# A change to a kernel

A Trainium2 kernel in raw Bass. Each change is traced through the code before it is run; then its result is given, and at the end why.

## The inputs

From the reference program:

~~~python
D_MODEL = 1024
BATCH = 1
SEQ = 256
DEPTH = 1
MEM_LEN = 256
ROPE_THETA = 500000.0
EPS = 1e-6
NEG = -1e30
Q_BLOCK = 128
N_BRANCH = 3
BRANCH_WIDTH = 512
A_HEADS = 8
A_HEAD_DIM = 64
A_ROT = A_HEAD_DIM // 4
IDX_HEADS = 8
IDX_DIM = 64
IDX_ROT = IDX_DIM // 4
TOPK_MAX = 256
B_HEADS = 8
B_NOPE = 64
B_ROPE = 32
B_VDIM = 64
B_QK = B_NOPE + B_ROPE
B_Q_RANK = 384
B_KV_RANK = 256
M_HEADS = 4
M_HEAD_DIM = 128
SPLITS = (
    A_HEADS * A_HEAD_DIM,
    A_HEADS * A_HEAD_DIM,
    A_HEADS * A_HEAD_DIM,
    IDX_HEADS * IDX_DIM,
    IDX_DIM,
    IDX_HEADS,
    BRANCH_WIDTH,
    B_Q_RANK,
    B_KV_RANK,
    B_ROPE,
    BRANCH_WIDTH,
    M_HEADS * M_HEAD_DIM,
    BRANCH_WIDTH,
    N_BRANCH * D_MODEL,
)
D_IN = (4 * A_HEADS * A_HEAD_DIM + IDX_DIM + IDX_HEADS + BRANCH_WIDTH
        + B_Q_RANK + B_KV_RANK + B_ROPE + BRANCH_WIDTH
        + M_HEADS * M_HEAD_DIM + BRANCH_WIDTH + N_BRANCH * D_MODEL)
CHUNK = 64
DA_HEADS = 4
DA_QK_DIM = D_MODEL // 16
def setup_inputs(seed=0):
    out = dict(first_inputs(seed))
    for name, value in second_inputs(seed + 1).items():
        if name != "x":
            out[name + "_2"] = value
    return out
def setup_inputs(seed=0):
    import zlib
    import numpy as np
    out = dict(_drawn_inputs(seed))
    spreads = {}
    factors = {'g_qn_a': 4.446,
     'g_kn_a': 7.616,
     'g_cq': 5.809,
     'g_ckv': 5.054,
     'g_qn_b': 5.232,
     'g_kn_b': 5.168,
     'g_mem': 8.0,
     'g_qn_m': 6.777,
     'g_kn_m': 7.871,
     'da_out_norm_2': 2.77,
     'norm_cross_2': 8.0,
     'norm_mem_2': 4.029,
     'cross_q_norm_2': 8.0,
     'cross_k_norm_2': 5.317,
     'b_group_2': 28.64,
     'b_expert_2': 29.377,
     'gla_out_norm_2': 4.15,
     'norm_ffn_2': 8.0}
    for name, (base, spread) in spreads.items():
        noise = np.random.default_rng([zlib.crc32(name.encode()), seed]).standard_normal(out[name].shape)
        drawn = base * np.exp(spread * noise) if base else spread * noise
        out[name] = __import__('jax').numpy.asarray(drawn.astype(out[name].dtype))
    for name, factor in factors.items():
        out[name] = (out[name] * factor).astype(out[name].dtype)
    return out
~~~

## The kernel

This version passes the check below. Parts that the changes do not touch are left out, as marked.

~~~python
import math
from contextlib import ExitStack
import numpy as np
import concourse.bass as bass
from concourse import mybir
F32 = mybir.dt.float32
I32 = mybir.dt.int32
BF16 = mybir.dt.bfloat16
U32 = mybir.dt.uint32
ALU = mybir.AluOpType
ACT = mybir.ActivationFunctionType
AX_X = mybir.AxisListType.X
P = 128
D = 1024
S = 256
TT = S // P
KD = D // P
EPS = 1e-6
NEG = -1e30
TAKEN = -3e38
# ... lines 21 to 23 left out
N_EXPERTS = 32
# ... lines 25 to 27 left out
GROUP = 4
CAP = 128 // GROUP
GROUPS = N_EXPERTS // GROUP
LAM_INIT = 0.8 - 0.6 * math.exp(0.0)
RSQRT_SEED = float(0x5F3759DF)
SLOT = KD * 512
RING = 4
# ... lines 35 to 41 stand in the diff
    with ctx:
        def sb(name, cols, dt=F32, parts=P):
            return ctx.enter_context(nc.sbuf_tensor(name, [parts, cols], dt))
        def sem(name):
            return ctx.enter_context(nc.semaphore(name))
# ... lines 47 to 49 left out
        ZT = BIG1[:, 0:3072]
        PT = BIG1[:, 3072:4096]
        X = BIG1[:, 4096:6144]
# ... lines 53 to 56 left out
        XT = BIG2[:, 3328:5376]
        R1 = sb("R1", TT * D)
        R2 = sb("R2", KD * S)
        R4 = sb("R4", 1536)
        R5 = sb("R5", 4096)
        SQE = sb("SQE", SLOT)
        ident = sb("ident", P)
# ... lines 64 to 74 stand in the diff
        GB = sb("GB", GB_N)
        pos_i = sb("pos_i", TT, I32)
        trig = PJ[:, 7936:8128]
        iota_i = trig[:, 0:64].bitcast(I32)
# ... lines 79 to 85 stand in the diff
        GR = EX[0:GC_N, 512:640]
        ROT = PT[:, 0:512]
# ... lines 88 to 90 left out
        RS = sb("RS", 32)
        SMALL = sb("SMALL", 80)
        FLAG = sb("FLAG", 1, I32)
        slots = [ring[:, i * SLOT:(i + 1) * SLOT] for i in range(RING)] + [PJ[:, 0:SLOT], PJ[:, SLOT:2 * SLOT]]
        def v2(t, n=D):
            return t[:, 0:TT * n].rearrange("p (t n) -> p t n", t=TT)
        def kt(ap, k):
            return ap.rearrange("p (k s) -> p k s", k=k)
        X3, R1v, R3v = v2(X), v2(R1), v2(R3)
        ZTv = v2(ZT)
        XT3, R2T = kt(XT[:, :], KD), kt(R2[:, :], KD)
# ... lines 102 to 109 left out
        KT4 = kt(R5[:, 2048:3072], 4)
        KIT = R5[:, 2048:2304]
# ... lines 112 to 118 stand in the diff
        KEN = PJ[:, 6656:7680].rearrange("p (c n d) -> p c n d", c=2, n=4)
        ATT = R5[:, 3072:4096].rearrange("p (t h q) -> p t h q", t=TT, h=4)
# ... lines 121 to 134 left out
        def rt(c, *dims):
            n = int(np.prod(dims))
            ap = RT[:, c:c + n]
# ... lines 138 to 149 stand in the diff
        M_pick, M_gpick = (R3[:, 768 + i * 256:1024 + i * 256].rearrange("p (t n) -> p t n", t=TT) for i in range(2))
        spare = [R5[:, :], SQE[:, :], BIG2[:, 1280:5376], BIG1[:, 2048:6144]]
        OUT = v2(R1)
        ACC = [ctx.enter_context(nc.psum_tensor(f"ACC{i}", [P, 1024], F32)) for i in range(2)]
        AUX = [ctx.enter_context(nc.psum_tensor(f"AUX{i}", [P, 512], F32)) for i in range(4)]
# ... lines 155 to 161 left out
        consts_ready = sem("consts_ready")
# ... lines 163 to 169 left out
        rows_squared = sem("rows_squared")
        mem_scaled = sem("mem_scaled")
        rows_normed = sem("rows_normed")
# ... lines 173 to 187 left out
        decay_a = sem("decay_a")
        decay_e = sem("decay_e")
# ... lines 190 to 204 stand in the diff
        moe_input = sem("moe_input")
        moe_gate = sem("moe_gate")
# ... lines 207 to 228 left out
        router_landed = sem("router_landed")
# ... lines 230 to 281 left out
        def slot_of(name):
            c = chunk_at[name]
            width = chunks[c][1]
            k = SLOT // width
            return slots[c % RING][:, 0:k * width].rearrange("p (k n) -> p k n", k=k)
        acc_no, aux_no, aux_uses, last_job = {}, {}, [0] * 4, {}
        def wait_full(eng, key):
            if key in acc_no:
                n = acc_no[key]
                eng.wait_ge(acc_full[n % 2], n // 2 + 1)
                return ACC[n % 2]
            b, n = aux_no[key]
            eng.wait_ge(aux_full[b], n + 1)
            return AUX[b]
        def wait_drained(eng, key):
            if key in acc_no:
                n = acc_no[key]
                eng.wait_ge(acc_free[n % 2], n // 2 + 1)
            else:
                b, n = aux_no[key]
                eng.wait_ge(aux_free[b], n + 1)
        def free_sem(key):
            return acc_free[acc_no[key] % 2] if key in acc_no else aux_free[aux_no[key][0]]
# ... lines 305 to 312 left out
        first_unit, n_units = {}, 0
# ... lines 314 to 322 left out
        jobs = {}
        for t in range(TT):
# ... lines 325 to 334 left out
            jobs["km", t] = [R1v[:, t, 128 * j:128 * j + 128] for j in range(4)]
            jobs["dq", t] = [DQ[:, t, 128 * j:128 * j + 128] for j in range(4)]
# ... lines 337 to 343 stand in the diff
        for t in range(TT):
            jobs["mix", t, 0] = [MIXA[:, t, 128 * j:128 * j + 128] for j in range(4)]
            jobs["mix", t, 1] = [MIXG[:, t, 128 * j:128 * j + 128] for j in range(4)]
# ... lines 347 to 358 stand in the diff
                  (GF[:, :], A["norm_ffn_2"][0].rearrange("(p k) -> p k", k=KD))]
# ... lines 360 to 368 left out
        def _(pe):
            def acc(key):
                n = len(acc_no)
                acc_no[key] = n
                if n >= 2:
                    pe.wait_ge(acc_free[n % 2], n // 2)
                return ACC[n % 2], acc_full[n % 2]
            def aux(b, key):
                n = aux_uses[b]
                aux_uses[b] += 1
                aux_no[key] = (b, n)
                if n:
                    pe.wait_ge(aux_free[b], n)
                return AUX[b], aux_full[b]
            def wait_chunk(name):
                c = chunk_at[name]
                pe.wait_ge(slot_landed[c % RING], landed_value[c])
            def project(name, lhs, k=KD, a=0, width=512, key=None, between=None):
                wait_chunk(name)
                bank, full = acc(key or name)
# ... lines 389 to 427 left out
            def turn(b, key):
                bank, full = aux(b, key)
                for j, src in enumerate(jobs[key]):
                    mm = nc.tensor.transpose(bank[0:src.shape[1], j * P:(j + 1) * P], src, ident[:, :])
                mm.then_inc(full, 1)
            def turn_rows(name, n, tiles=range(TT), spread=2):
                for t in tiles:
                    pe.wait_ge(rows_normed, 2 * n + t + 1)
                    for g in range(2):
                        turn(spread * t + g, (name, t, g))
            def wait_turned(name, tiles=range(TT)):
                for t in tiles:
                    for g in range(2):
                        wait_drained(pe, (name, t, g))
# ... lines 442 to 662 left out
            for t in range(TT):
                bank, full = aux(3, ("gla", t))
                for h in range(4):
# ... lines 666 to 668 left out
                    for c in range(2):
                        if 2 * t + c:
                            mm = nc.tensor.matmul(bank[64 * c:64 * c + 64, h * P:(h + 1) * P],
                                                  QLZ[:, h, t * P + 64 * c:t * P + 64 * c + 64],
                                                  ST[:, 2 * t + c - 1, h // 2, :], start=False, stop=(c == 1),
                                                  skip_group_check=True)
# ... lines 675 to 710 left out
            for t in range(TT):
                for g in range(2):
                    turn(2 * t + g, ("xk", t, g))
# ... lines 714 to 770 stand in the diff
                return stream[n % STREAM]
# ... lines 772 to 792 stand in the diff
                mm.then_inc(moe_turned, 1)
# ... lines 794 to 798 left out
                w = [kt(wait_weights(g, 2, e), 4) for e in range(GROUP)]
# ... lines 800 to 806 left out
                for h in range(2):
                    pe.wait_ge(moe_out[h], g + 1)
                    for t in range(TT):
                        nc.tensor.matmul(ACC[t][:, h * 512:(h + 1) * 512], M_place[:, t * P:(t + 1) * P],
                                         M_o[:, h * 512:(h + 1) * 512], start=False, stop=False, skip_group_check=True)
# ... lines 812 to 823 stand in the diff
                with pe.Fori(0, N_EXPERTS) as e:
                    for s in range(3):
                        pe.wait_ge(all_landed[s], e * 16 + 16)
                    for t in range(TT):
# ... lines 828 to 839 left out
                        for k in range(4):
                            for h in range(2):
                                mm = nc.tensor.matmul(ACC[t][:, h * 512:(h + 1) * 512], M_hidt[:, k, :],
                                                      all_down[:, k, h * 512:(h + 1) * 512], start=False, stop=False,
                                                      skip_group_check=True)
                        mm.then_inc(all_added, 1)
            for t in range(TT):
                for h in range(2):
                    mm = nc.tensor.matmul(ACC[t][:, h * 512:(h + 1) * 512], zeros[:, 0:64].bitcast(BF16),
                                          causal[:, :].bitcast(BF16), start=False, stop=True, skip_group_check=True)
            mm.then_inc(y_done, 1)
        @block.sync
        def _(sp):
            sp.dma_start(R1v, rows(A["mem"])).then_inc(mem_landed, 16)
            for dst, src in gains:
                sp.dma_start(dst, src).then_inc(gains_landed, 16)
            for c, (name, width, parts) in enumerate(chunks):
                if c >= RING:
                    wait_full(sp, last_job[chunks[c - RING][0]])
                for first, src in parts:
                    k, n = src.shape[1], src.shape[2]
                    dst = slot_of(name)[:, 0:k, first:first + n]
                    sp.dma_start(dst, src).then_inc(slot_landed[c % RING], 16)
                if c == 0:
                    sp.dma_start(X3, rows(A["x"])).then_inc(x_landed, 16)
                if c == RING - 1:
                    for dst, src in small:
                        sp.dma_start(dst, src, allow_slow_non_contiguous=dst.dtype == I32).then_inc(small_landed, 16)
                if name == "wout0":
                    wait_full(sp, ("merged", 1, 1))
                    wait_full(sp, ("merged", 1, 0))
# ... lines 871 to 878 stand in the diff
                        n = load_no(g, kind, e)
                        if n in (2, 3):
                            wait_full(sp, last_job[f"wcq{n - 2}"])
                        elif n == 4:
# ... lines 883 to 891 stand in the diff
                        sp.dma_start(stream[n % STREAM], w[g * GROUP + e].rearrange("(p k) n -> p (k n)", p=P)).then_inc(
                            moe_landed[n % STREAM], 16)
            sp.wait_ge(flag_ready, 1)
            fullest = sp.value_load(FLAG[0:1, 0:1])
            with sp.If(fullest > CAP):
                sp.wait_ge(moe_down, GROUPS)
                for w, dst, landed in ((WG, all_gates[0], 0), (WU, all_gates[1], 1), (WD, all_down, 2)):
                    sp.dma_start(dst, w[0].rearrange("(p k) n -> p k n", p=P)).then_inc(all_landed[landed], 16)
# ... lines 900 to 911 left out
        def _(pool):
            steps = [0]
            def link(ins):
                steps[0] += 1
                ins.then_inc(pool_steps, 1)
                pool.wait_ge(pool_steps, steps[0])
# ... lines 918 to 920 left out
            g.memset(past[:, :], 1.0)
# ... lines 922 to 927 stand in the diff
            link(g.iota(iota_i[:, :], pattern=[[1, 64]], base=0, channel_multiplier=0))
            g.tensor_copy(iota[:, :], iota_i[:, :])
            g.affine_select(out=ident[:, :], in_=ident[:, :], compare_op=ALU.not_equal, fill=1.0, base=0,
# ... lines 931 to 935 left out
            g.affine_select(out=future[:, :], in_=future[:, :], compare_op=ALU.is_gt, fill=0.0, base=0,
                            pattern=[[-1, P]], channel_multiplier=1)
# ... lines 938 to 946 stand in the diff
                tab = [trig[:, c + 16 * t:c + 16 * t + 16].rearrange("p (d s) -> p d s", s=step)[:, :, 0]
                       .unsqueeze(1).unsqueeze(1).broadcast_to([P, groups, 2, half]) for c in (160, 128)]
# ... lines 949 to 986 left out
            g.memset(causal[0:64, 192:256], NEG).then_inc(pads_cleared, 1)
# ... lines 988 to 991 left out
            pool.wait_ge(decay_e, 1)
# ... lines 993 to 998 stand in the diff
            steps = [0]
            def link(ins):
                steps[0] += 1
                ins.then_inc(act_steps, 1)
                act.wait_ge(act_steps, steps[0])
            def square_rows(n, src, junk, ready, tiles=range(TT)):
                for r in ready:
                    wait_drained(act, r) if r in acc_no else act.wait_ge(*r)
                for t in tiles:
                    last = a_.activation(junk[:, t, :], src[:, t, :], ACT.Square, scale=D ** -0.5,
                                         accum_out=SMALL[:, 64 + t:65 + t])
                last.then_inc(rows_squared, 1)
# ... lines 1011 to 1023 left out
            def drain_turned(key, dst, n, rows_=P):
                t = key[1]
                drain(key, [(dst[0:rows_, :, t * P:(t + 1) * P],
                             lambda b: b[0:rows_, 0:n * P].rearrange("p (k q) -> p k q", k=n))])
# ... lines 1028 to 1199 left out
            for t in range(TT):
# ... lines 1201 to 1205 left out
                if t:
                    for k in range(TT):
                        for h in range(2):
                            drain_turned(("xk", k, h), CK8[:, 4 * h:4 * h + 4, :], 4)
# ... lines 1210 to 1217 stand in the diff
                act.wait_ge(moe_gate, g + 1)
                a_.activation(M_gated, AUX[2][:, :], ACT.Tanh, scale=0.5).then_inc(moe_tanh, 1)
                act.wait_ge(moe_picks_turned, g + 1)
                a_.activation(M_place, AUX[3][:, 0:256], ACT.Copy).then_inc(moe_picks_t, 1)
                act.wait_ge(moe_down, g + 1)
                for h in range(2):
                    a_.activation(M_o[:, h * 512:(h + 1) * 512], AUX[2 + h][:, :], ACT.Copy).then_inc(moe_out[h], 1)
            act.wait_ge(flag_ready, 1)
            fullest = act.value_load(FLAG[0:1, 0:1])
            with act.If(fullest > CAP):
                with act.Fori(0, N_EXPERTS * TT) as u:
                    act.wait_ge(all_gate, u + 1)
                    a_.activation(M_gated, AUX[0][:, :], ACT.Tanh, scale=0.5).then_inc(all_tanh, 1)
            act.wait_ge(y_done, 1)
            a_.activation(OUT[:, 1, :], ACC[1][:, :], ACT.Copy).then_inc(out_ready2, 1)
        @block.vector
        def _(dve):
            v = nc.vector
            steps = [0]
            def link(ins):
# ... lines 1238 to 1244 stand in the diff
                seed = v.tensor_scalar(y.bitcast(I32), NWI[:, 0:n], -1.0, RSQRT_SEED, ALU.mult, ALU.add)
                if n > 1:
                    link(seed)
                if n == 1:
                    link(v.tensor_scalar(a, x, -0.5, None, ALU.mult))
                for k in range(3):
                    if n == 1:
                        link(v.scalar_tensor_tensor(out=b, in0=y, scalar=y, in1=a, op0=ALU.mult, op1=ALU.mult))
# ... lines 1253 to 1260 stand in the diff
                for t in range(TT):
                    v.tensor_scalar(dst[:, t, :], src[:, t, :], RS[:, t:t + 1], None, ALU.mult).then_inc(rows_normed, 1)
            def norm_tile(t, src, dst, squared):
                dve.wait_ge(rows_squared, squared)
                rsqrt(1, SMALL[:, 64 + t:65 + t])
                v.tensor_scalar(dst[:, t, :], src[:, t, :], RS[:, 0:1], None, ALU.mult).then_inc(rows_normed, 1)
            def drain_rows(name, dst, gain, tiles=range(TT), table=GC):
                for t in tiles:
                    for h in range(2):
                        key = (name, t, h)
                        bank = wait_full(dve, key)
                        v.tensor_tensor(dst[:, 4 * h:4 * h + 4, t * P:(t + 1) * P],
                                        bank[:, :].rearrange("p (k q) -> p k q", k=4),
                                        table[:, gain + 4 * h:gain + 4 * h + 4].unsqueeze(2).broadcast_to([P, 4, P]),
                                        ALU.mult).then_inc(free_sem(key), 1)
# ... lines 1276 to 1293 left out
            def hv(ap, h):
                return ap.rearrange("p (h w) -> p h w", h=h)
# ... lines 1296 to 1309 left out
                ins.then_inc(free_sem(("S", u)), 1)
# ... lines 1311 to 1326 left out
                free = free_sem(("O", u))
# ... lines 1328 to 1582 left out
            def apply_cross(T, gain, drained=None):
                def go():
                    if drained:
                        wait_drained(dve, drained)
                    for h in range(T.shape[1] // 256):
                        head = T[:, 256 * h:256 * h + 256]
# ... lines 1589 to 1593 left out
            def add_tile(key, t):
                bank = wait_full(dve, (key, t))
                v.tensor_tensor(X3[:, t, :], bank[:, :], X3[:, t, :], ALU.add).then_inc(free_sem((key, t)), 1)
                wait_drained(dve, (key, t))
            for t in range(TT):
                add_tile("wo", t)
                norm_tile(t, X3, ZTv, 6 + t)
                drain_rows("x2", XT3, GC_CROSS, [t])
            for t in range(TT):
                for h in range(2):
# ... lines 1604 to 1677 stand in the diff
                picks(M_gpick, 0, g)
# ... lines 1679 to 1741 left out
~~~

## The check

Each version is built for the chip and then run in the instruction-level simulator with its race detector on. The run must end, and the outputs must be finite and agree with the reference within bounds. A version can fail by a data race, a semaphore race, a deadlock, NaN or inf, wrong values, a read of memory that it has not written, or a refusal by the build. The simulator fills memory that was never written with NaN and refuses most reads of bytes that still belong to an earlier tile.

## Change 1, to the kernel above

~~~diff
--- before.py
+++ after.py
@@ -35,7 +35,7 @@
 STREAM = 10
 IN_QA, IN_KI, IN_ZA, IN_CQ, IN_CKV, IN_ZB, IN_QM, IN_ZM, IN_GATES = 0, 2048, 2120, 2632, 3016, 3304, 3816, 4328, 4840
 PJ_QA, PJ_KA, PJ_VA, PJ_QI, PJ_KI, PJ_WI, PJ_CKV, PJ_KR, PJ_CQ, PJ_QM, PJ_W = 0, 512, 1024, 1536, 2048, 2112, 2120, 2376, 2408, 2792, 3304
-GC_NORM, GC_MEM, GC_MIX, GC_CROSS, GC_MEM2, GC_CQ, GC_CKV, GC_GATEB, GC_N = 0, 8, 16, 24, 32, 40, 43, 45, 47
+GC_NORM, GC_MEM, GC_MIX, GC_CROSS, GC_MEM2, GC_CQ, GC_CKV, GC_GATEB, GC_FFN, GC_N = 0, 8, 16, 24, 32, 40, 43, 45, 47, 55
 GB_A, GB_B, GB_M, GB_DA, GB_DAO, GB_GLAO, GB_X, GB_ROUTE, GB_LAM, GB_N = 0, 128, 320, 576, 704, 832, 960, 1472, 1508, 1764
 def two_block_layer(nc, A, out):
     ctx = ExitStack()
@@ -64,11 +64,11 @@
         causal = sb("causal", S)
         past = sb("past", P)
         future = sb("future", P)
-        before = sb("before", P)
+        before = sb("before", P, BF16)
+        ones_h = sb("ones_h", P, BF16)
         ones = sb("ones", P)
         zeros = sb("zeros", P)
         iota = sb("iota", 64)
-        pref = sb("pref", 16)
         freq = sb("freq", 16)
         GC = sb("GC", GC_N)
         GF = sb("GF", KD)
@@ -79,7 +79,7 @@
         GW = PJ[0:16, 7680:7936]
         GRT = R4[0:16, 0:S]
         WR = R4[:, 0:KD * 36]
-        RT = R4[:, 512:1056]
+        RT = R4[:, 512:1184]
         SQ = SQE[:, 0:2048]
         SME = SQE[:, 2048:4096]
         SM, EX = SME[:, 0:1024], SME[:, 1024:2048]
@@ -112,7 +112,6 @@
         QBT, KBT = kt(R5[:, 0:2048], 8), kt(R5[:, 2048:4096], 8)
         QMT, KMT = kt(R5[:, 0:1024], 4), kt(R5[:, 1024:2048], 4)
         IX3, SEL3 = v2(IX, S), v2(SEL, S)
-        R_sel = RT[:, 0:64].rearrange("p (t n) -> p t n", t=TT)
         DQ, DK, DV, GV, GG = (PJ[:, i * 1024:(i + 1) * 1024].rearrange("p (t n) -> p t n", t=TT) for i in range(5))
         KNZ, KPZ, QLZ = (kt(ZT[:, i * 1024:(i + 1) * 1024], 4) for i in range(3))
         QP, QN, KE = (kt(PJ[:, 5120 + i * 512:5632 + i * 512], 2) for i in range(3))
@@ -138,12 +137,14 @@
             if len(dims) == 2:
                 return ap.rearrange("p (t n) -> p t n", t=dims[0])
             return ap.rearrange("p (t g j) -> p t g j", t=dims[0], g=dims[1]) if len(dims) == 3 else ap
-        R_log, R_m, R_m1, R_m2 = rt(64, TT, 36), rt(136, TT), rt(138, TT), rt(140, TT)
-        R_w4, R_gs, R_w8, R_el = rt(144, TT, 4), rt(152, TT, 4), rt(160, TT, 8), rt(176, TT, 8)
-        R_s1, R_s2, R_big = rt(192, TT, 8), rt(208, TT, 8), rt(224, TT, 4, 8)
-        R_dif, R_dif4, R_dif2 = RT[:, 288:298], rt(288, TT, 4), rt(296, TT)
-        R_exp, R_exp4, R_exp2 = RT[:, 300:310], rt(300, TT, 4), rt(308, TT)
-        R_gate, R_rank, R_over = rt(320, TT, 34), rt(400, TT, 34), rt(480, TT, 32)
+        R_log, R_left, R_open = rt(0, TT, 40), rt(80, TT, 8), rt(96, TT, 4)
+        R_top, R_first, R_two = rt(104, TT, 8), rt(120, TT, 8), rt(136, TT, 8)
+        R_le, R_rest, R_rank = rt(152, TT, 32), rt(216, TT, 32), rt(280, TT, 32)
+        R_dif, R_exp = rt(344, TT, 37), rt(418, TT, 37)
+        R_den, R_full = rt(492, TT), rt(494, 1)
+        R_gate, R_over = rt(496, TT, 32), rt(560, TT, 32)
+        SELH = rt(624, TT, 16).bitcast(BF16)
+        R_rs = SMALL[:, 76:78]
         M_xt = kt(R1[:, 0:1024], KD)
         M_o, M_gated, M_hid = R2[:, 0:1024], R2[:, 1024:1536], R2[:, 1536:2048]
         M_hidt, M_place = kt(R3[:, 0:512], 4), R3[:, 512:768]
@@ -190,15 +191,19 @@
         gla_products = sem("gla_products")
         gla_padded = sem("gla_padded")
         mix_ready = sem("mix_ready")
-        route_work = sem("route_work")
+        router_scaled = sem("router_scaled")
         route_exp = sem("route_exp")
+        rows_out = sem("rows_out")
+        x3_squared = sem("x3_squared")
+        x3_scale = sem("x3_scale")
+        rows_scaled = sem("rows_scaled")
+        x3_summed = sem("x3_summed")
         route_ready = sem("route_ready")
-        rank_ready = sem("rank_ready")
         flag_ready = sem("flag_ready")
         dve_steps = sem("dve_steps")
         act_steps = sem("act_steps")
         pool_steps = sem("pool_steps")
-        x_in_sum = sem("x_in_sum")
+        x3_done = sem("x3_done")
         moe_landed = [sem(f"moe_landed{i}") for i in range(STREAM)]
         moe_picks = sem("moe_picks")
         moe_gathered = sem("moe_gathered")
@@ -337,7 +342,7 @@
             jobs["dk", t] = [DK[:, t, 128 * j:128 * j + 128] for j in range(4)]
             for g in range(2):
                 for name, view in (("mem", R1v), ("x0", ZTv), ("merged", R1v), ("mem2", R3v), ("x1", ZTv),
-                                   ("x2", ZTv), ("x3", ZTv), ("xq", v2(R2)), ("xk", R1v)):
+                                   ("x2", ZTv), ("x3", X3), ("all", ZTv), ("xq", v2(R2)), ("xk", R1v)):
                     jobs[name, t, g] = [view[:, t, 512 * g + 128 * j:512 * g + 128 * j + 128] for j in range(4)]
         MIXA = R4[:, 0:1024].rearrange("p (t n) -> p t n", t=TT)
         MIXG = GG
@@ -347,12 +352,12 @@
         gains = [(GR[r:r + n, :], A[name][0].rearrange("(k p) -> k p", p=P)) for name, r, n in (
             ("g_norm", GC_NORM, 8), ("g_mem", GC_MEM, 8), ("norm_mix_2", GC_MIX, 8), ("norm_cross_2", GC_CROSS, 8),
             ("norm_mem_2", GC_MEM2, 8), ("g_cq", GC_CQ, 3), ("g_ckv", GC_CKV, 2),
-            ("gla_gate_b_2", GC_GATEB, 2))]
+            ("gla_gate_b_2", GC_GATEB, 2), ("norm_ffn_2", GC_FFN, 8))]
         small = [(GB[:, c:c + n], A[name][0:1, :].broadcast_to([P, n])) for name, c, n in (
             ("g_qn_a", GB_A, 64), ("g_kn_a", GB_A + 64, 64), ("g_qn_b", GB_B, 96), ("g_kn_b", GB_B + 96, 96),
             ("g_qn_m", GB_M, 128), ("g_kn_m", GB_M + 128, 128), ("da_q_norm_2", GB_DA, 64), ("da_k_norm_2", GB_DA + 64, 64),
             ("da_out_norm_2", GB_DAO, 128), ("gla_out_norm_2", GB_GLAO, 128), ("cross_q_norm_2", GB_X, 256),
-            ("cross_k_norm_2", GB_X + 256, 256), ("b_group_2", GB_ROUTE, 4), ("b_expert_2", GB_ROUTE + 4, 32),
+            ("cross_k_norm_2", GB_X + 256, 256), ("b_expert_2", GB_ROUTE, 32), ("b_group_2", GB_ROUTE + 32, 4),
             ("lambda_q1_2", GB_LAM, 64), ("lambda_k1_2", GB_LAM + 64, 64), ("lambda_q2_2", GB_LAM + 128, 64),
             ("lambda_k2_2", GB_LAM + 192, 64))]
         small += [(pos_i[:, :], A["positions"][0].rearrange("(t p) -> p t", p=P)), (GW[:, :], A["gla_gate_w_2"][0]),
@@ -714,57 +719,84 @@
             turn_queries(1)
             wait_turned("xq")
             wait_turned("xk")
-            attend("C", 0, 4)
-            for t in range(TT):
-                bank, full = acc(("wco", t))
-                for head in range(4):
-                    if t == 0:
-                        if head < 3:
-                            attend("C", 4 + head, 5 + head)
-                        wait_drained(pe, ("O", first_unit["C"] + head))
-                    elif head == 2:
-                        turn_rows("x3", 4, [0])
-                    for h in range(2):
-                        wait_chunk(f"wco{h}")
-                        for i in (2 * head, 2 * head + 1):
-                            mm = nc.tensor.matmul(bank[:, h * 512:(h + 1) * 512], XT3[:, i, t * P:(t + 1) * P],
-                                                  slot_of(f"wco{h}")[:, i, :], start=(i == 0), stop=(i == KD - 1),
-                                                  skip_group_check=True)
+            def start_sum(t):
+                for h in range(2):
+                    wait_drained(pe, ("wcq", t, h))
+                for h in range(2):
+                    nc.tensor.matmul(ACC[t][:, h * 512:(h + 1) * 512], ident[:, :], X3[:, t, h * 512:(h + 1) * 512],
+                                     start=True, stop=False, skip_group_check=True)
+            WR3 = WR[:, :].rearrange("p (k n) -> p k n", k=KD)
+            def add_wco(t, h, ks):
+                wait_chunk(f"wco{h}")
+                for i in ks:
+                    mm = nc.tensor.matmul(ACC[t][:, h * 512:(h + 1) * 512], XT3[:, i, t * P:(t + 1) * P],
+                                          slot_of(f"wco{h}")[:, i, :], start=False, stop=False, skip_group_check=True)
+                return mm
+            def turn_x3(b, t, h):
+                pe.wait_ge(rows_out, 2 * t + h + 1)
+                turn(b, ("x3", t, h))
+            def score_experts(t):
+                bank, full = aux(3, ("router", t))
+                for i in range(KD):
+                    if i % 4 == 0:
+                        wait_drained(pe, ("x3", t, i // 4))
+                    mm = nc.tensor.matmul(bank[:, 0:36], R2T[:, i, t * P:(t + 1) * P], WR3[:, i, :],
+                                          start=(i == 0), stop=(i == KD - 1))
                 mm.then_inc(full, 1)
-            for h in range(2):
-                last_job[f"wco{h}"] = ("wco", 1)
-            pe.wait_ge(router_landed, 32)
-            bank, full = aux(2, "router")
-            WR3 = WR[:, :].rearrange("p (k n) -> p k n", k=KD)
-            def start_sum(t):
-                wait_drained(pe, ("wco", t))
-                for h in range(2):
-                    mm = nc.tensor.matmul(ACC[t][:, h * 512:(h + 1) * 512], ident[:, :], X3[:, t, h * 512:(h + 1) * 512],
-                                          start=True, stop=False, skip_group_check=True)
-                return mm
-            for t in range(TT):
+            def count_before(t):
+                pe.wait_ge(route_ready, t + 1)
+                bank, full = aux(3, ("ranks", t))
+                mm = nc.tensor.matmul(bank[:, 0:32], before[:, :], SELH[:, t, :], start=True, stop=(t == 0))
                 if t:
-                    start_sum(0)
-                    turn_rows("x3", 4, [1], spread=0)
-                wait_turned("x3", [t])
-                for i in range(KD):
-                    mm = nc.tensor.matmul(bank[:, 36 * t:36 * t + 36], XT3[:, i, t * P:(t + 1) * P], WR3[:, i, :],
-                                          start=(i == 0), stop=(i == KD - 1))
-            mm.then_inc(full, 1)
-            start_sum(1).then_inc(x_in_sum, 1)
-            pe.wait_ge(route_ready, 1)
-            bank, full = aux(1, "ranks")
-            nc.tensor.matmul(bank[:, 0:32], before[:, :], R_sel[:, 0, :], start=True, stop=True)
-            nc.tensor.matmul(bank[:, 32:64], before[:, :], R_sel[:, 1, :], start=True, stop=False)
-            nc.tensor.matmul(bank[:, 32:64], ones[:, :], R_sel[:, 0, :], start=False, stop=True)
-            nc.tensor.matmul(bank[:, 64:96], ones[:, :], R_sel[:, 0, :], start=True, stop=False)
-            nc.tensor.matmul(bank[:, 64:96], ones[:, :], R_sel[:, 1, :], start=False, stop=True).then_inc(full, 1)
-            def gather():
+                    mm = nc.tensor.matmul(bank[:, 0:32], ones_h[:, :], SELH[:, 0, :], start=False, stop=True)
+                mm.then_inc(full, 1)
+            def gather(t):
+                for k in range(KD):
+                    mm = nc.tensor.matmul(AUX[k // 4][:, (k % 4) * P:(k % 4 + 1) * P], ZTv[:, t, k * P:(k + 1) * P],
+                                          M_pick[:, t, :], start=(t == 0), stop=(t == TT - 1), skip_group_check=True)
+                    if t and k % 4 == 3:
+                        mm.then_inc(moe_gathered, 1)
+            def gather_next(g):
                 for k in range(KD):
                     for t in range(TT):
                         mm = nc.tensor.matmul(AUX[k // 4][:, (k % 4) * P:(k % 4 + 1) * P], ZTv[:, t, k * P:(k + 1) * P],
                                               M_pick[:, t, :], start=(t == 0), stop=(t == TT - 1))
-                mm.then_inc(moe_gathered, 1)
+                    if k % 4 == 3:
+                        mm.then_inc(moe_gathered, 1)
+            start_sum(0)
+            attend("C", 0, 2)
+            start_sum(1)
+            attend("C", 2, 4)
+            for head in range(4):
+                if head < 3:
+                    attend("C", 4 + head, 5 + head)
+                wait_drained(pe, ("O", first_unit["C"] + head))
+                for h in range(2):
+                    mm = add_wco(0, h, (2 * head, 2 * head + 1))
+            mm.then_inc(x3_done, 1)
+            add_wco(1, 0, range(0, 4))
+            turn_x3(0, 0, 0)
+            turn_x3(1, 0, 1)
+            add_wco(1, 0, range(4, KD)).then_inc(x3_done, 1)
+            pe.wait_ge(router_scaled, 1)
+            score_experts(0)
+            add_wco(1, 1, range(0, 4))
+            turn_x3(2, 1, 0)
+            add_wco(1, 1, range(4, KD)).then_inc(x3_done, 1)
+            count_before(0)
+            turn_x3(2, 1, 1)
+            score_experts(1)
+            pe.wait_ge(moe_picks, 1)
+            pe.wait_ge(rows_scaled, 1)
+            gather(0)
+            count_before(1)
+            pe.wait_ge(rows_scaled, 2)
+            pe.wait_ge(moe_picks, 2)
+            gather(1)
+            wait_drained(pe, ("ranks", 1))
+            bank, full = aux(3, "totals")
+            nc.tensor.matmul(bank[:, 0:32], ones_h[:, :], SELH[:, 0, :], start=True, stop=False)
+            nc.tensor.matmul(bank[:, 0:32], ones_h[:, :], SELH[:, 1, :], start=False, stop=True).then_inc(full, 1)
             def wait_weights(g, kind, e):
                 n = load_no(g, kind, e)
                 pe.wait_ge(moe_landed[n % STREAM], 16 * (n // STREAM + 1))
@@ -772,21 +804,20 @@
             def expert_rows(bank, g, kind, done):
                 w = [kt(wait_weights(g, kind, e), KD) for e in range(GROUP)]
                 for k in range(KD):
+                    if k % 4 == 0:
+                        pe.wait_ge(moe_input, 2 * g + k // 4 + 1)
                     for e in range(GROUP):
                         r = slice(CAP * e, CAP * e + CAP)
                         mm = nc.tensor.matmul(bank[r, :], M_xt[:, k, r], w[e][:, k, :], start=(k == 0), stop=(k == KD - 1))
                 mm.then_inc(done, 1)
-            pe.wait_ge(moe_picks, 1)
-            wait_drained(pe, "router")
-            wait_drained(pe, "ranks")
-            gather()
             for g in range(GROUPS):
-                pe.wait_ge(moe_input, g + 1)
                 expert_rows(AUX[2], g, 0, moe_gate)
+                if g == 0:
+                    wait_drained(pe, "totals")
                 expert_rows(AUX[3], g, 1, moe_up)
                 if g + 1 < GROUPS:
-                    pe.wait_ge(moe_picks, g + 2)
-                    gather()
+                    pe.wait_ge(moe_picks, g + 3)
+                    gather_next(g + 1)
                 pe.wait_ge(moe_hidden, g + 1)
                 for j in range(4):
                     mm = nc.tensor.transpose(AUX[2][:, j * P:(j + 1) * P], M_hid[:, j * P:(j + 1) * P], ident[:, :])
@@ -812,12 +843,12 @@
             pe.wait_ge(flag_ready, 1)
             fullest = pe.value_load(FLAG[0:1, 0:1])
             with pe.If(fullest > CAP):
-                pe.wait_ge(moe_input, GROUPS)
+                pe.wait_ge(moe_input, 2 * GROUPS)
                 for h in range(2):
                     pe.wait_ge(moe_out[h], GROUPS)
                 for t in range(TT):
                     for g in range(2):
-                        for j, src in enumerate(jobs["x3", t, g]):
+                        for j, src in enumerate(jobs["all", t, g]):
                             mm = nc.tensor.transpose(AUX[2 * t + g][:, j * P:(j + 1) * P], src, ident[:, :])
                 mm.then_inc(all_rows_turned, 1)
                 pe.wait_ge(all_input, 1)
@@ -871,8 +902,8 @@
                     sp.dma_start(R1v, rows(A["mem_2"])).then_inc(mem2_landed, 16)
             wait_full(sp, ("mix", 1, 1))
             wait_full(sp, ("mix", 1, 0))
-            for name, a, b in (("w_group_2", 0, 4), ("w_expert_2", 4, 36)):
-                sp.dma_start(kt(WR, KD)[:, :, a:b], A[name][0].rearrange("(p k) n -> p k n", k=KD)).then_inc(router_landed, 16)
+            for name, a, b in (("w_group_2", 32, 36), ("w_expert_2", 0, 32)):
+                sp.dma_start(kt(WR, KD)[:, :, a:b], A[name][0].rearrange("(k p) n -> p k n", p=P)).then_inc(router_landed, 16)
             for g in range(GROUPS):
                 for kind, w in enumerate((WG, WU, WD)):
                     for e in range(GROUP):
@@ -883,9 +914,10 @@
                             wait_full(sp, ("S", first_unit["C"] + 3))
                             wait_full(sp, ("T", first_unit["C"] + 3))
                         elif n in (6, 7):
-                            wait_full(sp, last_job[f"wco{n - 6}"])
-                        elif n == 8:
-                            sp.wait_ge(x_in_sum, 1)
+                            sp.wait_ge(x3_done, n - 4)
+                        elif n == 9:
+                            wait_full(sp, ("x3", 1, 1))
+                            sp.wait_ge(rows_scaled, 2)
                         elif n >= STREAM:
                             before_g, before_kind = (n - STREAM) // GROUP // 3, (n - STREAM) // GROUP % 3
                             sp.wait_ge((moe_gate, moe_up, moe_down)[before_kind], before_g + 1)
@@ -922,6 +954,7 @@
             g.memset(future[:, :], 1.0)
             g.memset(before[:, :], 1.0)
             g.memset(ones[:, :], 1.0)
+            g.memset(ones_h[:, :], 1.0)
             g.memset(zeros[:, :], 0.0)
             for j in range(16):
                 g.memset(freq[:, j:j + 1], float(np.float32(THETA) ** np.float32(-j / 16)))
@@ -938,9 +971,8 @@
             link(g.affine_select(out=before[:, :], in_=before[:, :], compare_op=ALU.is_gt, fill=0.0, base=0,
                                  pattern=[[1, P]], channel_multiplier=-1))
             link(g.memset(past[0:64, 64:128], 0.0))
-            link(g.memset(future[64:128, 0:64], 0.0))
-            g.tensor_scalar(pref[:, 0:8], iota[:, 0:8], -1.0, 8.0, ALU.mult, ALU.add)
-            g.tensor_scalar(pref[:, 8:12], iota[:, 0:4], -1.0, 4.0, ALU.mult, ALU.add).then_inc(consts_ready, 1)
+            g.memset(future[64:128, 0:64], 0.0).then_inc(consts_ready, 1)
+            pool.wait_ge(consts_ready, 1)
             g.memset(QPAD, 0.0).then_inc(pads_cleared, 1)
             def rope(view, t, off, half, step, groups):
                 x = view[:, :, off:off + 2 * half].rearrange("p g (a d) -> p g a d", a=2)
@@ -993,6 +1025,14 @@
             g.tensor_tensor(QP, kt(GQ, 2), kt(EP, 2), ALU.mult)
             g.tensor_tensor(QN, kt(GQ, 2), kt(EN, 2), ALU.mult)
             g.tensor_tensor(KE, kt(GK, 2), kt(EE, 2), ALU.mult).then_inc(gla_products, 1)
+            for t in range(TT):
+                wait_full(pool, ("mix", t, 0))
+            g.memset(R_log[:, :, 36:40], NEG)
+            g.memset(R_first, -TAKEN)
+            g.memset(R_two, -TAKEN)
+            pool.wait_ge(router_landed, 32)
+            g.tensor_tensor(kt(WR, KD), kt(WR, KD), GC[:, GC_FFN:GC_FFN + KD].unsqueeze(2).broadcast_to([P, KD, 36]),
+                            ALU.mult).then_inc(router_scaled, 1)
         @block.scalar
         def _(act):
             a_ = nc.scalar
@@ -1210,8 +1250,24 @@
                 for h in range(2):
                     drain_turned(("xq", t, h), CQ8[:, 4 * h:4 * h + 4, :], 4)
             soften("C")
-            for t in range(TT):
-                square_rows(5, X3, ZTv, [("wco", t)], [t])
+            def square_x3(t, h):
+                act.wait_ge(x3_done, 1 + t + (t and h))
+                a_.activation(SQ[:, (2 * t + h) * 512:(2 * t + h + 1) * 512], ACC[t][:, h * 512:(h + 1) * 512], ACT.Square,
+                              scale=D ** -0.5, accum_out=SMALL[:, 64 + 2 * t + h:65 + 2 * t + h]).then_inc(x3_squared, 1)
+            def scale_rows(t):
+                act.wait_ge(x3_scale, t + 1)
+                a_.activation(ZTv[:, t, :].rearrange("q (k p) -> q k p", k=KD), X3[:, t, :].rearrange("q (p k) -> q k p", k=KD),
+                              ACT.Copy, scale=R_rs[:, t:t + 1]).then_inc(rows_scaled, 1)
+            square_x3(0, 0)
+            square_x3(0, 1)
+            for h in range(2):
+                drain_turned(("x3", 0, h), R2T[:, 4 * h:4 * h + 4, :], 4)
+            square_x3(1, 0)
+            scale_rows(0)
+            drain_turned(("x3", 1, 0), R2T[:, 0:4, :], 4)
+            square_x3(1, 1)
+            drain_turned(("x3", 1, 1), R2T[:, 4:8, :], 4)
+            scale_rows(1)
             act.wait_ge(route_exp, 1)
             a_.activation(R_exp, R_dif, ACT.Exp).then_inc(route_exp, 1)
             for g in range(GROUPS):
@@ -1238,7 +1294,7 @@
                 steps[0] += 1
                 ins.then_inc(dve_steps, 1)
                 dve.wait_ge(dve_steps, steps[0])
-            def rsqrt(n, src):
+            def rsqrt(n, src, out=None):
                 x, y, a, b = (NW[:, i * 32:i * 32 + n] for i in range(4))
                 link(v.tensor_scalar(x, src, EPS, None, ALU.add))
                 link(v.tensor_scalar(NWI[:, 0:n], x.bitcast(I32), 1, None, ALU.logical_shift_right))
@@ -1253,8 +1309,11 @@
                     else:
                         link(v.tensor_tensor(a, y, y, ALU.mult))
                         link(v.scalar_tensor_tensor(out=b, in0=a, scalar=-0.5, in1=x, op0=ALU.mult, op1=ALU.mult))
-                    dst = RS[:, 0:n] if k == 2 else y
-                    link(v.scalar_tensor_tensor(out=dst, in0=b, scalar=1.5, in1=y, op0=ALU.add, op1=ALU.mult))
+                    dst = y if k < 2 else RS[:, 0:n] if out is None else out
+                    ins = v.scalar_tensor_tensor(out=dst, in0=b, scalar=1.5, in1=y, op0=ALU.add, op1=ALU.mult)
+                    if k == 2 and out is not None:
+                        return ins
+                    link(ins)
             def norm_rows(n, src, dst, squared):
                 dve.wait_ge(rows_squared, squared)
                 rsqrt(2, SMALL[:, 64:66])
@@ -1604,74 +1663,80 @@
                     c = slice(t * D + h * 512, t * D + h * 512 + 512)
                     norm_heads(SQ[:, c], 2, 256, apply_cross(R2[:, c], GB_X, ("wcq", t, h)), 1)
             attention("C")
-            for t in range(TT):
-                add_tile("wco", t)
-                dve.wait_ge(rows_squared, 8 + t)
-                rsqrt(1, SMALL[:, 64 + t:65 + t])
-                v.tensor_scalar(ZTv[:, t, :].rearrange("q (k p) -> q k p", k=KD),
-                                X3[:, t, :].rearrange("q (p k) -> q k p", k=KD), RS[:, 0:1], None,
-                                ALU.mult).then_inc(rows_normed, 1)
-                drain_rows("x3", XT3, 0, [t], GF)
-            b4 = lambda ap, n: ap.unsqueeze(2).broadcast_to([P, TT, n])
-            bank = wait_full(dve, "router")
-            v.tensor_tensor(R_log, bank[:, 0:72].rearrange("p (t n) -> p t n", t=TT),
-                            GB[:, GB_ROUTE:GB_ROUTE + 36].unsqueeze(1).broadcast_to([P, TT, 36]),
-                            ALU.add).then_inc(free_sem("router"), 1)
-            wait_drained(dve, "router")
-            lg, le = R_log[:, :, 0:4], R_log[:, :, 4:36].rearrange("p t (g j) -> p t g j", g=4)
-            def first_best(x, n, m, w, one, pr):
-                link(v.tensor_reduce(m, x, AX_X, ALU.max))
-                link(v.tensor_tensor(w, x, b4(m, n), ALU.is_equal))
-                link(v.tensor_tensor(w, w, pr.unsqueeze(1).broadcast_to([P, TT, n]), ALU.mult))
-                link(v.tensor_reduce(R_m, w, AX_X, ALU.max))
-                link(v.tensor_tensor(one, w, b4(R_m, n), ALU.is_equal))
-            first_best(lg, 4, R_m1, R_w4, R_gs, pref[:, 8:12])
-            link(v.tensor_tensor(R_dif4, lg, b4(R_m1, 4), ALU.subtract))
-            link(v.tensor_tensor(R_big, le, R_gs.unsqueeze(3).broadcast_to([P, TT, 4, 8]), ALU.mult))
-            link(v.tensor_reduce(R_el, R_big.rearrange("p t g j -> p t j g"), AX_X, ALU.add))
-            first_best(R_el, 8, R_m1, R_w8, R_s1, pref[:, 0:8])
-            link(v.scalar_tensor_tensor(out=R_el, in0=R_s1, scalar=NEG, in1=R_el, op0=ALU.mult, op1=ALU.add))
-            first_best(R_el, 8, R_m2, R_w8, R_s2, pref[:, 0:8])
-            v.tensor_tensor(R_dif2, R_m2, R_m1, ALU.subtract).then_inc(route_exp, 1)
-            dve.wait_ge(route_exp, 2)
-            link(v.tensor_reduce(R_m1, R_exp4, AX_X, ALU.add))
-            link(v.scalar_tensor_tensor(out=R_m2, in0=R_exp2, scalar=1.0, in1=R_m1, op0=ALU.add, op1=ALU.mult))
-            link(v.reciprocal(R_m1, R_m2))
-            link(v.tensor_tensor(R_m2, R_m1, R_exp2, ALU.mult))
-            link(v.tensor_tensor(R_w8, R_s1, b4(R_m1, 8), ALU.mult))
-            link(v.tensor_tensor(R_el, R_s2, b4(R_m2, 8), ALU.mult))
-            link(v.tensor_tensor(R_w8, R_w8, R_el, ALU.add))
-            link(v.tensor_tensor(R_s1, R_s1, R_s2, ALU.add))
-            for t in range(TT):
-                for dst, src in ((R_gate[:, t, 0:32], R_w8), (R_sel[:, t, :], R_s1)):
-                    ins = v.tensor_tensor(hv(dst, 4), R_gs[:, t, :].unsqueeze(2).broadcast_to([P, 4, 8]),
-                                          src[:, t, :].unsqueeze(1).broadcast_to([P, 4, 8]), ALU.mult)
-            ins.then_inc(route_ready, 1)
-            bank = wait_full(dve, "ranks")
-            link(v.tensor_reduce(R_m[:, 0:1], bank[:, 64:96], AX_X, ALU.max))
-            v.tensor_copy(FLAG[:, :], R_m[:, 0:1]).then_inc(flag_ready, 1)
-            rk = R_rank[:, :, 0:32]
-            link(v.scalar_tensor_tensor(out=rk, in0=bank[:, 0:64].rearrange("p (t n) -> p t n", t=TT), scalar=1.0,
-                                        in1=R_sel, op0=ALU.add, op1=ALU.mult))
-            link(v.tensor_scalar(rk, rk, -1.0, None, ALU.add))
-            link(v.tensor_scalar(R_over, rk, CAP - 0.5, 0.5, ALU.is_gt, ALU.mult))
-            v.tensor_tensor(R_over, R_over, R_gate[:, :, 0:32], ALU.mult).then_inc(free_sem("ranks"), 1)
-            wait_drained(dve, "ranks")
-            pl = iota[:, 0:CAP].unsqueeze(1).broadcast_to([P, GROUP, CAP])
+            def take_x3(t, h):
+                dve.wait_ge(x3_done, 1 + t + (t and h))
+                v.tensor_copy(X3[:, t, h * 512:(h + 1) * 512], ACC[t][:, h * 512:(h + 1) * 512]).then_inc(rows_out, 1)
+            def scale_of(t):
+                dve.wait_ge(x3_squared, 2 * t + 2)
+                dve.wait_ge(rows_out, 2 * t + 2)
+                c = 64 + 2 * t
+                v.tensor_tensor(SMALL[:, c:c + 1], SMALL[:, c:c + 1], SMALL[:, c + 1:c + 2], ALU.add).then_inc(x3_summed, 1)
+                dve.wait_ge(x3_summed, t + 1)
+                rsqrt(1, SMALL[:, c:c + 1], R_rs[:, t:t + 1]).then_inc(x3_scale, 1)
+                dve.wait_ge(x3_scale, t + 1)
+            def route(t):
+                bank = wait_full(dve, ("router", t))
+                v.scalar_tensor_tensor(out=R_log[:, t, 0:36], in0=bank[:, 0:36], scalar=R_rs[:, t:t + 1],
+                                       in1=GB[:, GB_ROUTE:GB_ROUTE + 36], op0=ALU.mult,
+                                       op1=ALU.add).then_inc(free_sem(("router", t)), 1)
+                wait_drained(dve, ("router", t))
+                link(v.tensor_reduce(R_first[:, t, 0:1], R_log[:, t, 32:36], AX_X, ALU.max))
+                link(v.match_replace(R_left[:, t, :], R_first[:, t, :], R_log[:, t, 32:40], TAKEN))
+                link(v.tensor_scalar(R_open[:, t, :], R_left[:, t, 0:4], -2e38, NEG, ALU.is_gt, ALU.mult))
+                link(v.tensor_tensor(hv(R_le[:, t, :], 4), hv(R_log[:, t, 0:32], 4),
+                                     R_open[:, t, :].unsqueeze(2).broadcast_to([P, 4, 8]), ALU.add))
+                link(v.max(R_top[:, t, :], R_le[:, t, :]))
+                link(v.tensor_copy(R_two[:, t, 0:2], R_top[:, t, 0:2]))
+                link(v.match_replace(R_rest[:, t, :], R_two[:, t, :], R_le[:, t, :], TAKEN))
+                v.tensor_scalar(SELH[:, t, :], R_rest[:, t, :], -2e38, None, ALU.is_lt).then_inc(route_ready, 1)
+            def rank(t):
+                dve.wait_ge(route_ready, t + 1)
+                bank = wait_full(dve, ("ranks", t))
+                v.scalar_tensor_tensor(out=R_rank[:, t, :], in0=bank[:, 0:32], scalar=1.0, in1=SELH[:, t, :], op0=ALU.add,
+                                       op1=ALU.mult).then_inc(free_sem(("ranks", t)), 1)
+                wait_drained(dve, ("ranks", t))
+            pl = iota[:, 1:CAP + 1].unsqueeze(1).broadcast_to([P, GROUP, CAP])
             permuted = M_hid.rearrange("q (k p) -> q p k", k=4)
             def picks(dst, t, g):
                 return v.tensor_tensor(dst[:, t, :].rearrange("p (e c) -> p e c", e=GROUP), pl,
                                        R_rank[:, t, GROUP * g:GROUP * g + GROUP].unsqueeze(2).broadcast_to([P, GROUP, CAP]),
                                        ALU.is_equal)
             def take_input(g):
-                dve.wait_ge(moe_gathered, g + 1)
-                for h in range(2):
-                    ins = v.tensor_tensor(M_xt[:, 4 * h:4 * h + 4, :], AUX[h][:, :].rearrange("p (k c) -> p k c", k=4),
-                                          GF[:, 4 * h:4 * h + 4].unsqueeze(2).broadcast_to([P, 4, P]), ALU.mult)
-                ins.then_inc(moe_input, 1)
-            picks(M_pick, 0, 0)
+                for h in range(2):
+                    dve.wait_ge(moe_gathered, 2 * g + h + 1)
+                    v.tensor_tensor(M_xt[:, 4 * h:4 * h + 4, :], AUX[h][:, :].rearrange("p (k c) -> p k c", k=4),
+                                    GF[:, 4 * h:4 * h + 4].unsqueeze(2).broadcast_to([P, 4, P]),
+                                    ALU.mult).then_inc(moe_input, 1)
+            take_x3(0, 0)
+            take_x3(0, 1)
+            scale_of(0)
+            route(0)
+            take_x3(1, 0)
+            rank(0)
+            picks(M_pick, 0, 0).then_inc(moe_picks, 1)
+            take_x3(1, 1)
+            scale_of(1)
+            route(1)
+            rank(1)
             picks(M_pick, 1, 0).then_inc(moe_picks, 1)
+            v.tensor_tensor(R_dif[:, :, 0:32], R_le, R_top[:, :, 0:1].broadcast_to([P, TT, 32]), ALU.subtract)
+            v.tensor_tensor(R_dif[:, :, 32:36], R_log[:, :, 32:36], R_first[:, :, 0:1].broadcast_to([P, TT, 4]), ALU.subtract)
+            v.tensor_tensor(R_dif[:, :, 36:37], R_top[:, :, 1:2], R_top[:, :, 0:1], ALU.subtract).then_inc(route_exp, 1)
             take_input(0)
+            dve.wait_ge(route_exp, 2)
+            link(v.tensor_reduce(R_den, R_exp[:, :, 32:36], AX_X, ALU.add))
+            link(v.scalar_tensor_tensor(out=R_den, in0=R_exp[:, :, 36], scalar=1.0, in1=R_den, op0=ALU.add, op1=ALU.mult))
+            link(v.reciprocal(R_den, R_den))
+            for t in range(TT):
+                ins = v.scalar_tensor_tensor(out=R_gate[:, t, :], in0=R_exp[:, t, 0:32], scalar=R_den[:, t:t + 1],
+                                             in1=SELH[:, t, :], op0=ALU.mult, op1=ALU.mult)
+            link(ins)
+            bank = wait_full(dve, "totals")
+            link(v.tensor_reduce(R_full, bank[:, 0:32], AX_X, ALU.max))
+            v.tensor_copy(FLAG[:, :], R_full).then_inc(flag_ready, 1)
+            link(v.tensor_scalar(R_over, R_rank, CAP + 0.5, 0.5, ALU.is_gt, ALU.mult))
+            v.tensor_tensor(R_over, R_over, R_gate, ALU.mult).then_inc(free_sem("totals"), 1)
+            wait_drained(dve, "totals")
             for g in range(GROUPS):
                 if g:
                     dve.wait_ge(moe_picks_turned, g)
~~~

### Trace

1. Hunks in order:
- GC grows by GC_FFN at 47, GC_N 55. `before` becomes BF16, `ones_h` is added, `pref` goes.
- RT widens to R4[:, 512:1184]; the router views are renumbered; R_rs = SMALL[:, 76:78].
- Semaphores: router_scaled, rows_out, x3_squared, x3_scale, rows_scaled, x3_summed and x3_done in; route_work, rank_ready and x_in_sum out.
- Job "x3" now reads X3; "all" reads ZTv. The gains table gets `norm_ffn_2` at its end; the small table is reordered.
- PE: the residual sum lives in ACC[0], ACC[1]; x3 turns, per-tile router, ranks, gathers and totals are rewritten. moe_input counts two per group.
- SP: router weights in a new layout; load n = 6, 7 wait on x3_done, n = 8 loses its wait, n = 9 gains two.
- Pool: constants, pads in R_log, R_first, R_two, and WR scaled by GC.
- ACT: square_x3 (junk in SQ), scale_rows, R2T drains.
- DVE: take_x3, scale_of, route, rank, picks, gates.

2. Layout. The last RT views are R_over 560..623 and SELH 624..655, inside 672 columns; 512 + 672 = 1184 is inside R4's 1536. WR is R4 columns 0..287, disjoint. R_dif spans 344..417, R_exp 418..491, R_den 492..493, R_full 494. No overlap. GC_FFN ends at row 55 of the `GR` view. SMALL 76..77 is inside 80 and clear of 64..67.

3. Who writes the padding before it is read? `match_replace` reads R_log[:, t, 32:40], R_first[:, t, :] and R_two. Pool memsets R_log 36:40, R_first and R_two, then increments router_scaled after multiplying WR. PE waits `router_scaled, 1` before score_experts(0), and DVE's route(0) waits that bank full. So the pads precede DVE's writes and reads through PE. Pool's memsets wait both ("mix", t, 0) jobs, whose source MIXA overlaps R4 512:1024; closed. The WR DMA also waits on the mix jobs, and Pool waits router_landed 32, the total of two DMAs.

4. Counts. x3_done reaches 1 after tile 0, 2 after tile 1 half 0, 3 after tile 1 half 1. `1 + t + (t and h)` gives 1, 1, 2, 3. rows_out values 1..4 match `2 * t + h + 1`. moe_gathered: gather(1) increments at k = 3 and 7, giving 1 and 2, as take_input(0) asks; gather_next(1) gives 3 and 4. moe_picks: 1 and 2 for group 0, then PE asks g + 3. All four agree, provided later groups keep adding one.

5. Does the PE order cycle? count_before(0) waits route_ready 1, which needs router 0, already issued. DVE route(0), take_x3(1,0), rank(0) then need x3_done 2 and ranks 0, both issued by then. PE's turn_x3(2, 1, 1) needs rows_out 4, after take_x3(1, 1), which follows rank(0) and x3_done 3. ACT's square_x3(1, 1) needs x3_done 3, issued before. scale_rows(0) needs x3_scale 1, set before DVE's route(0). No cycle appears in the printed lines.

6. Is the ACC sum sound? Each half is one 2 KiB bank; start_sum opens it with start=True and every later matmul has start=False, so it accumulates. The totals chain in AUX[3] opens with start=True after ("ranks", 1) is drained. Writes into one half of ACC[1] while ACT or DVE reads the other use different banks.

7. Are two engines reading one ACC bank together? ACT: `act.wait_ge(x3_done, 1 + t + (t and h))` then reads ACC[t] half h. DVE: the same wait, then `v.tensor_copy(X3..., ACC[t]...)` from the same half. At x3_done = 1 both are released onto ACC[0][:, 0:512], all 128 partitions. scale_of orders DVE after x3_squared only later; take_x3 has no wait on it, and ACT has no wait on rows_out before the square. The Trainium skill, PSUM page, lists ScalarE-read with VectorE-read on one bank and quadrant as raising PSUM_COLLISION. This is a real unordered conflict for the chip; whether the detector counts read against read is not settled here.

8. Where does the square's junk output go? Formerly `square_rows(5, X3, ZTv, ...)` wrote ZTv. Now it writes `SQ[:, (2 * t + h) * 512:...]`, and `SQ = SQE[:, 0:2048]`. SQE is also `spare[1]`, one of the expert-weight stream slots. A load is D*512 elements over 128 partitions, 4096 columns, the whole of SQE. So which stream number is SQE, and what holds its load back?

9. The definition of `stream` is left out, but the SP waits are printed: n in (2, 3) on wcq jobs, n = 4 on ("S", first + 3) and ("T", first + 3), n in (6, 7) on x3_done, n = 9 on ("x3", 1, 1) and rows_scaled 2. The six slots plus four spares make STREAM = 10. S and T of the last C unit release R5 (scores' operands) and SQE (SM, EX live in SQE[2048:4096]), so 4 and 5 fit R5 and SQE. x3_done 3 releases XT in BIG2 for n = 8, and n = 9's waits fit X in BIG1.

10. With SQE at n = 5 (group 0, kind 1, expert 1), SP issues the DMA once T of unit 3 is full. ACT's square_x3(0, 0) starts at x3_done 1, which PE raises after all of head 3's O and wco work, later than T. ACT waits nothing on moe_landed[5], and SP waits nothing on x3_squared before n = 5. The DMA write of SQE[:, 0:4096] and ACT's write of SQ[:, 0:512] are unordered; the next three squares likewise. PE later waits moe_landed and multiplies by SQE, so junk squares could also stand in the up weights.

11. Does the conclusion depend on the unseen order? At n = 8 the strongest wait already passed is x3_done 3, the same release as square_x3(1, 1), so SQE there still races. Only n = 9 follows the squares, through rows_scaled 2 after them on ACT. But then BIG1, which holds X3, would load earlier than X3's last reads. Either assignment leaves an unordered access.

12. Other operands. Pool's WR product is SBUF only. `before`, `ones_h` and SELH are all BF16 and hold 0 or 1. ZTv written by scale_rows is read by gather after rows_scaled waits. R2T drains are waited by score_experts half by half. Nothing nearer to a refusal shows.

13. Weighing: the SQE overlap is unordered on every schedule, a write against a DMA write; the shared ACC read is a second conflict of the same class. Corrupted up weights would be the later consequence. The forecast is a data race, met before any comparison of values.

Verdict before the run: it fails with a data race (chance of passing: 8 in 100).

### Result

The version failed with a data race.

~~~text
PsumBankConflict: PSUM bank conflict (core 0): Activation READ(ACC0) and the earlier DVE READ(ACC0) both use PSUM bank 0, partitions 0-31, and nothing orders them: the earlier instruction is DVE instruction #669 and engine Activation is only synchronized with DVE instructions through #668.
Prior Instruction I-5484 : DVE TensorCopy wait:S[x3_done]>=1 out=[dt.float32@BIG1_set+4096:[[6144, 128], [1, 512]]] in=[dt.float32@ACC0_set:[[1024, 128], [1, 512]]]  update:S[rows_out]++1
Current Instruction I-4083 : ACT Activation wait:S[x3_done]>=1 out=[dt.float32@SQE_set:[[4096, 128], [1, 512]], dt.float32@SMALL_set+64:[[80, 128], [1, 1]]] in=[dt.float32@ACC0_set:[[1024, 128], [1, 512]], 0, 0.03125, 0] func=ActivationFunctionType.Square  update:S[x3_squared]++1
~~~

## Trying a fix

Step 7: DVE I-5484's copy and ACT I-4083's Square both read ACC0 bank 0 after `x3_done` reaches 1, mutually unordered. Squaring the copied `X3` half after `rows_out` orders all four pairs. Step 10's likely SQE overlap goes too: junk returns to `ZTv`, outside the stream spares.

~~~diff
--- before.py
+++ after.py
@@ -1252,6 +1252,6 @@
             soften("C")
             def square_x3(t, h):
-                act.wait_ge(x3_done, 1 + t + (t and h))
-                a_.activation(SQ[:, (2 * t + h) * 512:(2 * t + h + 1) * 512], ACC[t][:, h * 512:(h + 1) * 512], ACT.Square,
+                act.wait_ge(rows_out, 2 * t + h + 1)
+                a_.activation(ZTv[:, t, h * 512:(h + 1) * 512], X3[:, t, h * 512:(h + 1) * 512], ACT.Square,
                               scale=D ** -0.5, accum_out=SMALL[:, 64 + 2 * t + h:65 + 2 * t + h]).then_inc(x3_squared, 1)
             def scale_rows(t):
~~~

ACT leaves the `ACC` banks here, and `rows_out` values 1 to 4 order each copy before its square. DVE's third copy needs `route(0)`, whose drains ACT issues before its third square, so no cycle appears. The `x3_scale` chain orders junk before `scale_rows` overwrites `ZTv`. `rows_scaled` still releases `X3`. The main risk is a hidden fault in left-out lines, such as the `moe_picks` loop; passing is more likely than not. Chance of passing: 72 in 100.

The patched version gave wrong values.

~~~text
output 0 (1, 256, 1024): relative error 1.969e-01 (under 2e-2 is asked for); farthest at (0, 51, 802): -10.540497779846191 for 171.55540466308594
~~~

### A second try, on top of the first

The first fault is gone, and a wrong sum that it hid now shows; the message names an element, not a line. In `gather(t)`, change 1 makes `t` the outer order, yet every `k` of tile 0 has `start=(t == 0)`. Four column blocks share one AUX bank, and the Trainium skill's PSUM page says that such a start clears written-bits over the whole bank. After `gather(0)` only the blocks of k = 3 and 7 keep their bits, so `gather(1)` overwrites the other six instead of adding. Group 0's experts lose six eighths of tile 0's inputs; row 51 is in tile 0. A repair must start each bank once, at `k % 4 == 0`. `gather_next` closes each block before the next start, so it stays.

~~~diff
--- before.py
+++ after.py
@@ -754,5 +754,6 @@
                 for k in range(KD):
                     mm = nc.tensor.matmul(AUX[k // 4][:, (k % 4) * P:(k % 4 + 1) * P], ZTv[:, t, k * P:(k + 1) * P],
-                                          M_pick[:, t, :], start=(t == 0), stop=(t == TT - 1), skip_group_check=True)
+                                          M_pick[:, t, :], start=(t == 0 and k % 4 == 0), stop=(t == TT - 1),
+                                          skip_group_check=True)
                     if t and k % 4 == 3:
                         mm.then_inc(moe_gathered, 1)
~~~

The start at k = 0 or 4 clears the bank's bits. The other three blocks then overwrite and set theirs, and `gather(1)` adds to all four. Nothing printed writes AUX[0] or AUX[1] between the two gathers, and no wait or count changes. The risk left is another value fault in the routing or in the left-out overflow path; the recounted gates and ranks agree with the old ones, so passing is likely. Chance of passing: 88 in 100.

The patched version passed the check.

The pass confirms both repairs together: ordered reads of ACC, and one start per AUX bank that cures the lost sums; it was not run on a chip. ACT's Square of each half now waits for DVE's copy of that half. The first try named left-out lines as the main risk, but the fault it left stood in the printed `gather(t)`. Moving the junk to `ZTv` rests on the left-out `stream` order, and no run tested it alone. "A repair must start each bank once" is too strong: closing each block before the next start, as `gather_next` does, would also serve.

## Why change 1 failed

The Trainium skill's PSUM page gives both deciding rules. First, no two engines may touch one bank and quadrant at once, reads against reads included. In the earlier kernel ACT squared X3 in SBUF after `wait_drained` on ("wco", t), so only DVE read that bank. On the chip the page reports PSUM_COLLISION and mostly wrong data for overlapping reads, so the shared release is harmful.

Second, a matmul with start set clears written-bits, not data, over the whole bank in the quadrants it writes; a later one without it overwrites where the bit is clear. The earlier `gather()` ran both tiles of a column block before starting the next block, so a block's sum was finished when a neighbour's start cleared its bits.

The trace in hindsight. Step 7 found the real pair, the same semaphore value and the page's rule. Step 13 ranked it "a second conflict" behind the SQE overlap, so the leading cause was not the reported one. The first result settles step 7's doubt: the checker counts read against read. Steps 9 and 10 rest on the left-out `stream` order; SQE at n = 5 is likely, but no run showed it, and the patched version's squares write `ZTv` instead. Step 4 counted the increments of `gather(1)` and step 6 checked the starts of ACC and the totals, but neither looked at the starts in `gather(0)`. The wrong values after the first try and the pass after the second bear that fault out.

To carry over. When a change lets two of PE, ACT and DVE access the same PSUM bank and quadrant, check that something orders the two accesses, even if both only read; one semaphore value that releases both does not. When it reorders accumulating matmuls, check that no start clears the written-bits of a sum still open in the same bank.
